# A change to a kernel

A Trainium2 kernel in raw Bass. Each change is traced through the code before it is run; then its result is given, and at the end why.

## The inputs

From the reference program:

~~~python
D_MODEL = 1024
BATCH = 1
SEQ = 256
DEPTH = 1
CHUNK = 64
N_ATTN_HEADS = 8
HEAD_DIM = 64
D_ATTN = N_ATTN_HEADS * HEAD_DIM
D_LRU = D_MODEL - D_ATTN
N_LRU_BLOCKS = 8
LRU_BLOCK = D_LRU // N_LRU_BLOCKS
CONV_WIDTH = 4
LRU_C = 8.0
N_IDX_HEADS = 8
IDX_DIM = 64
TOPK_MAX = 256
Q_BLOCK = 128
NUM_BUCKETS = 32
MAX_DISTANCE = 128
D_FF = 2816
N_MOD = 9
EPS = 1e-6
SPLIT_SIZES = (D_ATTN, D_ATTN, D_ATTN, N_IDX_HEADS * IDX_DIM, IDX_DIM, N_IDX_HEADS, D_LRU, D_LRU)
D_IN = sum(SPLIT_SIZES)
DEPTH_2 = 2
HGRN_WIDTH = D_MODEL // 4
HGRN_HEADS = HGRN_WIDTH // HEAD_DIM
HGRN_KEY_DIM = HEAD_DIM
HGRN_VAL_DIM = HEAD_DIM
HGRN_KEY_WIDTH = HGRN_HEADS * HGRN_KEY_DIM
HGRN_CHUNK = 64
ATTN_WIDTH = 3 * D_MODEL // 8
ATTN_HEADS = ATTN_WIDTH // HEAD_DIM
DILATED_PAIRS = ((128, 1), (512, 4), (2048, 16))
ATTN_BLOCK = 128
MAX_DISTANCE_2 = 2048
SSM_WIDTH = D_MODEL - HGRN_WIDTH - ATTN_WIDTH
SSM_HEADS = SSM_WIDTH // HEAD_DIM
SSM_GROUPS = 2
SSM_STATE = 128
SSM_CONV = 4
def setup_inputs(seed=0):
    out = dict(first_inputs(seed))
    for name, value in second_inputs(seed + 1).items():
        if name != "x":
            out[name + "_2"] = value
    return out
def setup_inputs(seed=0):
    import zlib
    import numpy as np
    out = dict(_drawn_inputs(seed))
    spreads = {}
    factors = {'lru_conv_b': 3.131,
     'lru_b_a': 8.0,
     'lru_b_i': 8.0,
     'hgrn_norm_w_2': 8.0,
     'q_norm_w_2': 8.0,
     'k_norm_w_2': 8.0,
     'rel_bias_2': 5.023,
     'ssm_conv_b_2': 3.081,
     'ssm_d_2': 8.0,
     'ssm_norm_w_2': 3.837,
     'ffn_norm_w_2': 8.0,
     'peer_w_query_2': 3.271,
     'peer_sub_keys_2': 3.271,
     'peer_down_2': 3.576,
     'peer_up_2': 3.219}
    for name, (base, spread) in spreads.items():
        noise = np.random.default_rng([zlib.crc32(name.encode()), seed]).standard_normal(out[name].shape)
        drawn = base * np.exp(spread * noise) if base else spread * noise
        out[name] = jnp.asarray(drawn.astype(out[name].dtype))
    for name, factor in factors.items():
        out[name] = (out[name] * factor).astype(out[name].dtype)
    return out
~~~

## The kernel

This version passes the check below. Parts that the changes do not touch are left out, as marked.

~~~python
import numpy as np
import concourse.bass as bass
from concourse import mybir
F32 = mybir.dt.float32
F32R = mybir.dt.float32r
BF16 = mybir.dt.bfloat16
F16 = mybir.dt.float16
U32 = mybir.dt.uint32
ACT = mybir.ActivationFunctionType
ALU = mybir.AluOpType
AX = mybir.AxisListType.X
P = 128
T = 256
# ... lines 14 to 20 left out
NSPLIT = 3
LO0 = HI0 + NSPLIT * 4096
HT0 = LO0 + NSPLIT * 4096
S0 = HT0 + 16384
# ... lines 25 to 57 left out
NORM = {s: n for n, s in enumerate(STAGES)}
# ... lines 59 to 84 left out
    def inc(self, name, what):
        return self.step(name, what, 1)
# ... lines 87 to 91 left out
    def late(self, *events):
        most = {}
        for what in events:
            if what in self.value:
                name, n = self.value[what]
                most[name] = max(n, most.get(name, 0))
            else:
                assert not self.final, what
        out = []
        for name, n in most.items():
            if self.passed.get(name, 0) < n:
                self.passed[name] = n
                out.append((self.sem(name), n))
        return out
class Counted:
    def then_inc(self, sem, n):
        return self
class Counting:
    def wait_ge(self, sem, n):
        pass
# ... lines 112 to 119 left out
class Program:
    def __init__(self, nc, ctx, ins, out):
        self.nc, self.ctx, self.ins, self.out = nc, ctx, ins, out
        self.k = Book(nc, ctx)
        self.nt = 0
        self.ident = self.sb("ident", [P, 128], F32, CONST0)
        self.ones = self.sb("ones", [P, 128], F32, CONST0 + 512)
        self.bigI = self.sb("bigI", [P, 128], BF16, CONST0 + 1024)
        self.iota = self.sb("iota", [P, 128, 2], BF16, CONST0 + 1280)
        small = CONST0 + 1792
        self.small = small
        self.raw = [self.sb("raw", [P, 2, 1024], F32, o) for o in RING + OPEN + MORE]
        self.whi = self.sb("whi", [P, NSPLIT, 1024], F32R, HI0)
# ... lines 133 to 138 stand in the diff
        self.v1 = a("v1", [P, NV1])
        self.mod = a("mod", [P, 72])
        self.cb = a("cb", [P, D])
        self.lc = a("lc", [P, 8])
        self.lc_sp = a("sp", [P, 7, 4])
        self.mhalf = self.sb("mhalf", [P, 16], F32, small)
        self.st = self.sb("st", [P, 2, 2, 3], F32, small + 64)
        self.norms = self.sb("norms", [P, 4, 8], F32, small + 128)
        self.xn = [self.sb("xn", [P, D], F32, o) for o in (HT0 + 8192, HT0)]
        self.md = self.sb("md", [P, 24], F32, A0 - 96)
        self.bias = []
# ... lines 150 to 159 left out
    def sb(self, name, shape, dt, off):
        size = int(np.prod(shape[1:])) * (2 if dt in (BF16, F16) else 4)
        assert BASE + off + size <= BASE + END, (name, off, size)
        self.nt += 1
        return self.nc.alloc_sbuf_tensor_at(f"{name}_{self.nt}", list(shape), dt, offset=BASE + off)
    def area(self, start, end=END):
        at = [start]
        def place(name, shape, dt=F32):
            size = int(np.prod(shape[1:])) * (2 if dt in (BF16, F16) else 4)
            t = self.sb(name, shape, dt, at[0])
# ... lines 170 to 176 left out
    def stream(self):
        i, ada = self.ins, self.ins["w_ada"]
        self.units, self.kinds, self.slots, self.parts = [], [], [], []
        def unit(src, kind):
# ... lines 181 to 184 left out
            for half in range({"w": 2, "pad": 1, "ada": 0}[kind]):
                self.parts[u].append(len(self.slots))
                self.slots.append((u, half))
# ... lines 188 to 205 left out
        for l in range(2):
            for name in ("w_in2", "w_out2", "w_query", "down", "up"):
# ... lines 208 to 211 left out
        self.place, self.before, held = [], [], {}
# ... lines 213 to 220 left out
        for u, kind in enumerate(self.kinds):
# ... lines 222 to 224 left out
    def load(self, e, upto):
        k = self.k
        while self.loaded < upto:
# ... lines 228 to 236 left out
            if len(RING) <= r < len(RING + OPEN):
                for h in range(2):
                    w = slice(1024 * h, 1024 * h + 1024)
# ... lines 240 to 244 left out
    def raw_of(self, i):
        u, half = self.slots[i]
        return self.raw[self.place[u]][:, half, :]
    def hi(self, e, upto):
        k = self.k
        while self.n_hi <= min(upto, len(self.slots) - 1):
            i = self.n_hi
            u, half = self.slots[i]
            for w in k.late(("raw", u, half), *([("used", i - NSPLIT)] if i >= NSPLIT else [])):
                e.wait_ge(*w)
            e.activation(self.whi[:, i % NSPLIT, :], self.raw_of(i), ACT.Copy, bias=0.0,
                         scale=1.0).then_inc(*k.inc("w_hi", ("hi", i)))
            self.n_hi += 1
    def lo(self, e, upto, pool=False):
        k = self.k
        while self.n_lo <= min(upto, len(self.slots) - 1):
# ... lines 261 to 266 left out
            if (i in ON_POOL) == pool:
                n = i % NSPLIT
                for w in k.late(("hi", i)):
                    e.wait_ge(*w)
                e.tensor_tensor(self.wlo[:, n, :], self.raw_of(i), self.whi[:, n, :].bitcast(F32),
# ... lines 272 to 283 left out
        e.matmul(out, lh, rh, start=first, stop=False)
        e.matmul(out, lh, rl, start=False, stop=False)
        return e.matmul(out, ll, rh, start=False, stop=stop)
    def chan(self, e, i, n, out, m=128, ahead=False):
        k, hi, lo = self.k, self.whi[:, i % NSPLIT, :], self.wlo[:, i % NSPLIT, :]
        for c in range(8):
            s = slice(c * 128, c * 128 + m)
# ... lines 291 to 296 stand in the diff
    def chan_pair(self, e, i, n, outs, banks):
        k, one = self.k, banks[0] == banks[1]
        for a, b in ((0, 0), (1, 0), (0, 1)):
            for c in range(8):
                s, h = slice(c * 128, c * 128 + 128), (self.HH, self.HL)[b]
                for j in range(2):
                    first, stop = (a, b, c) == (0, 0, 0), (a, b, c) == (0, 1, 7)
                    for w in k.late((("hi", "lo")[a], i + j), (("hh", "hl")[b], n, c),
                                    *(self.free[banks[j]] if first else [])):
                        e.wait_ge(*w)
                    part = (self.whi, self.wlo)[a][:, (i + j) % NSPLIT, :]
                    t = e.matmul(outs[j], part[:, s], h[:, c, :], start=first and not (j and one),
                                 stop=stop and (j == 1 or not one))
        t.then_inc(*k.inc("pe_used", ("used", i)))
        k.same(("used", i + 1), ("used", i))
    def tok_half(self, e, i, n, outs, s):
        k, hi, lo = self.k, self.whi[:, i % NSPLIT, :], self.wlo[:, i % NSPLIT, :]
        for w in k.late(("hi", i), ("lo", i)):
            e.wait_ge(*w)
        for tt in range(2):
            for kk in range(4):
                c = 4 * s + kk
                for w in k.late(("hh", n, c), ("hl", n, c)):
                    e.wait_ge(*w)
                q, v = slice(tt * 128, tt * 128 + 128), slice(kk * 256, kk * 256 + 256)
                t = self.three(e, outs[tt], (self.HH[:, c, q], self.HL[:, c, q]), (hi[:, v], lo[:, v]), c == 0 and tt == 0,
                               c == 7 and tt == 1)
        t.then_inc(*k.inc("pe_used", ("used", i)))
    def bank(self, e, *banks):
        for w in self.k.late(*[x for b in banks for x in self.free[b]]):
            e.wait_ge(*w)
    def rows_part(self, e, tag, i, hi, lo, c, need, tt, h, bank, first, stop):
        k = self.k
        wh, wl = self.whi[:, i % NSPLIT, :], self.wlo[:, i % NSPLIT, :]
        for w in k.late(("hi", i), ("lo", i), *need, *(self.free[bank] if first else [])):
            e.wait_ge(*w)
        s, v = slice(tt * 128, tt * 128 + 128), slice(h * 512, h * 512 + 512)
        c = c % hi.shape[1]
        return self.three(e, self.ps[:, bank, :], (hi[:, c, s], lo[:, c, s]), (wh[:, v], wl[:, v]), first, stop)
    def rows_main(self, e, tag, i, hi, lo, order, need, banks, j):
# ... lines 337 to 339 left out
        t.then_inc(*self.k.inc("pe_used", ("used", i + j)))
# ... lines 341 to 347 left out
    def rows_second(self, e, tag, i, hi, lo, order, need, banks):
# ... lines 349 to 351 left out
        t.then_inc(*self.k.inc("pe_used", ("used", i + n - 3)))
    def rows_third(self, e, tag, i, hi, lo, order, need, banks, h):
# ... lines 354 to 356 left out
        if h:
            t.then_inc(*self.k.inc("pe_used", ("used", i + n - 2)))
            self.k.same(("used", i + n - 1), ("used", i + n - 2))
            self.k.same((tag, "rows", 1, 1), ("used", i + n - 2))
        else:
            t.then_inc(*self.k.inc("pe_rows", (tag, "rows", 1, 0)))
    def norm_sums_act(self, e, n, tt, after=()):
        k = self.k
        for h in range(2):
            s = slice(512 * h, 512 * h + 512)
# ... lines 367 to 370 left out
    def sums_pool(self, e, what, st):
# ... lines 372 to 377 left out
        e.tensor_tensor(st[:, 2:3], st[:, 0:1], st[:, 1:2], ALU.add).then_inc(*k.inc("pool_norm", ("sum", *what)))
        for w in k.late(("sum", *what)):
# ... lines 380 to 395 left out
    def norm_scale_act(self, e, n, tt):
# ... lines 397 to 399 left out
        e.activation(self.xn[tt][:, 512:1024], self.x[:, tt, 512:1024], ACT.Copy, bias=0.0,
                     scale=self.st[:, tt, 0, 2:3]).then_inc(*k.inc("act_norm", ("xn", n, tt, 1)))
    def norm_turn(self, e, n, tt):
        k = self.k
        for c in range(8):
# ... lines 405 to 407 left out
            t = e.transpose(self.ps[:, b, at:at + 128], self.xn[tt][:, c * 128:c * 128 + 128], self.ident[:, :])
# ... lines 409 to 413 left out
    def norm_apply_act(self, e, n, gain, shift, need):
        k = self.k
        for c in range(8):
            b = c // 2
            src = self.ps[:, b, 256 * (c % 2):256 * (c % 2) + 256]
            for w in k.late(("turn", n, 1 if b == 0 else 3), *need):
                e.wait_ge(*w)
            if shift is None:
                e.activation(self.HH[:, c, :], src, ACT.Copy, bias=0.0,
                             scale=gain[:, c:c + 1]).then_inc(*k.inc("act_h", ("hh", n, c)))
            else:
                e.activation(self.HH[:, c, :], src, ACT.Identity, bias=shift[:, c:c + 1],
                             scale=gain[:, c:c + 1]).then_inc(*k.inc("act_h", ("hh", n, c)))
    def norm_apply_dve(self, e, n, gain, shift, f, need):
        k = self.k
        for b in range(4):
            for c in (2 * b, 2 * b + 1):
                src, g = self.ps[:, b, 256 * (c % 2):256 * (c % 2) + 256], gain[:, c:c + 1]
                for w in k.late(("turn", n, 1 if b == 0 else 3), ("hh", n, 2 * b + 1), *need):
                    e.wait_ge(*w)
                if shift is None:
                    e.scalar_tensor_tensor(self.HL[:, c, :], src, g, self.HH[:, c, :].bitcast(F32), ALU.mult,
                                           ALU.subtract).then_inc(*k.inc("dve_h", ("hl", n, c)))
                    k.same(("applied", n, b), ("hl", n, c))
# ... lines 438 to 441 left out
            for c in (2 * b, 2 * b + 1):
                if shift is not None and c in (1, 3, 7):
                    for w in k.late(("f", n, c), ("hh", n, c)):
                        e.wait_ge(*w)
                    e.tensor_tensor(self.HL[:, c, :], f[:, c, :], self.HH[:, c, :].bitcast(F32),
                                    ALU.subtract).then_inc(*k.inc("dve_h", ("hl", n, c)))
    def norm_apply_pool(self, e, n, f):
        k = self.k
        for c in (0, 2, 4, 5, 6):
            for w in k.late(("f", n, c), ("hh", n, c)):
                e.wait_ge(*w)
            e.tensor_tensor(self.HL[:, c, :], f[:, c, :], self.HH[:, c, :].bitcast(F32),
                            ALU.subtract).then_inc(*k.inc("pool_h", ("hl", n, c)))
# ... lines 455 to 469 left out
    def gate_pe(self, e, tag, banks, dg):
        k = self.k
        for h in range(2):
            b = banks[h]
            self.bank(e, b)
            for j in range(4):
                for w in k.late((tag, "dg", 4 * h + j)):
                    e.wait_ge(*w)
                t = e.matmul(self.ps[:, b, j * 128:j * 128 + 128], self.ones[:, :], dg[:, 4 * h + j, :], start=True, stop=True)
            t.then_inc(*k.inc("pe_gate", (tag, "gate spread", h)))
            self.free[b] = [(tag, "gb", h)]
    def gate_act(self, e, tag, banks, out):
        k = self.k
        for h in range(2):
            for w in k.late((tag, "gate spread", h)):
                e.wait_ge(*w)
            e.activation(out[:, h * 512:h * 512 + 512], self.ps[:, banks[h], :], ACT.Copy, bias=0.0,
# ... lines 487 to 500 left out
    def residual_act(self, e, n, tt, y, ready, after=()):
# ... lines 502 to 522 left out
    def add_y(self, e, n, tt, ready, after=()):
        k = self.k
        for h in range(2):
# ... lines 526 to 528 left out
            e.tensor_tensor(x, x, self.ps[:, b, :], ALU.add).then_inc(*k.inc("dve_x", ("x", n, tt, h)))
# ... lines 530 to 601 left out
    def setup_pool(self, e):
# ... lines 603 to 605 left out
        for n, (name, _, rb, oh, _, _) in enumerate(self.bias):
# ... lines 607 to 610 left out
    def setup_act(self, e):
# ... lines 612 to 617 left out
        e.activation(self.cb[:, :].rearrange("p (h n) -> p h n", h=2), self.ps[:, 6:8, :], ACT.Silu, bias=0.0,
# ... lines 619 to 624 left out
    def setup_pe(self, e):
# ... lines 626 to 628 left out
        for h in range(2):
            t = e.matmul(self.ps[:, 6 + h, :], self.ones[0:1, :], self.cb[0:1, 512 * h:512 * h + 512], start=True, stop=True)
        t.then_inc(*k.inc("pe_setup", "c spread"))
        self.free[6] = self.free[7] = ["silu"]
# ... lines 633 to 638 left out
    def setup_dve(self, e):
        k = self.k
        for h in range(2):
            w = slice(512 * h, 512 * h + 512)
# ... lines 643 to 649 left out
    def ffn_tiles(self, opens):
# ... lines 651 to 655 left out
        if opens:
            t.f, t.h = self.sb("f", [P, 8, T], F32, END - 8192), self.sb("h", [P, T], F32, END - 9216)
            t.gv = self.sb("gv", [P, 16], F32, END - 8192)
# ... lines 659 to 663 left out
        t.first, t.results, late = 8 if opens else 0, [], list(range(8 if opens else 0))
# ... lines 665 to 668 left out
        t.down = t.slot + 2 * F_CH
        return t
    def ready(self, t, c):
        return ("open", c) if c < t.first else ("used", t.slot + 2 * c + 1)
    def with_result(self, t, e, result, c):
        n = c - t.first
        late = list(range(t.first))[2 * n:2 * n + 2]
        return [lambda x=x: result(e, t, x) for x in late] + [lambda: None] * (2 - len(late))
    def opening_dve(self, e, t):
# ... lines 678 to 681 left out
        mod, bias = (x[:, 0:16].rearrange("p (a n) -> p a n", a=2) for x in (self.mod, v))
        for c in range(8):
# ... lines 684 to 696 left out
            e.tensor_scalar(self.HH[:, c, :], t.f[:, c, :], g, s, ALU.mult, ALU.add).then_inc(*k.inc("dve_h", ("hh", 0, c)))
            if c == 0:
                for w in k.late(("turn", 0, 2)):
                    e.wait_ge(*w)
                e.tensor_copy(t.f[:, 4:6, :].rearrange("p a t -> p (a t)"),
                              self.ps[:, 2, :]).then_inc(*k.inc("dve_open", ("copied", 2)))
            e.tensor_scalar(t.h[:, :], t.f[:, c, :], g, s, ALU.mult, ALU.add).then_inc(*k.inc("dve_open", ("f", 0, c)))
            for w in k.late(("f", 0, c), ("hh", 0, c)):
                e.wait_ge(*w)
            e.tensor_tensor(self.HL[:, c, :], t.h[:, :], self.HH[:, c, :].bitcast(F32),
                            ALU.subtract).then_inc(*k.inc("dve_h", ("hl", 0, c)))
            for half in range(2):
                self.lo(e, 2 * c + half)
    def opening_act(self, e, t):
        k = self.k
        def copy(b):
            for w in k.late(("turn", 0, b)):
                e.wait_ge(*w)
            e.activation(t.f[:, 2 * b:2 * b + 2, :].rearrange("p a t -> p (a t)"), self.ps[:, b, :], ACT.Copy, bias=0.0,
# ... lines 716 to 726 left out
    def opening_pe(self, e, t):
        k = self.k
        for c in range(8):
            for half in range(2):
                i = 2 * c + half
                for a, b in ((0, 0), (0, 1), (1, 0)):
                    part = (self.whi, self.wlo)[a][:, i % NSPLIT, :]
                    for j in range(8):
# ... lines 735 to 744 left out
                        elif (a, j) == (1, 7):
                            m.then_inc(*k.inc("pe_open", ("used", i)))
        for q in range(8):
            self.free[q] = [("u", t.tag, q)]
    def ffn_result_act(self, e, t, c):
# ... lines 750 to 754 left out
        e.activation(t.g[:, r, :], self.ps[:, b, 0:T], ACT.Silu, bias=0.0, scale=1.0).then_inc(*k.inc("act_ffn", ("g", t.tag, c)))
        if at:
            self.ffn_part_act(e, t, t.results[at - 1])
    def ffn_part_act(self, e, t, c):
# ... lines 759 to 761 left out
        e.activation(t.AH[:, c, :], t.u[:, r, :], ACT.Copy, bias=0.0, scale=1.0).then_inc(*k.inc("act_ffn", ("ah", t.tag, c)))
    def ffn_result_dve(self, e, t, c):
# ... lines 764 to 768 left out
        e.tensor_tensor(t.u[:, r, :], t.g[:, r, :], self.ps[:, b, T:2 * T], ALU.mult).then_inc(*k.inc("dve_ffn", ("u", t.tag, c)))
# ... lines 770 to 777 left out
    def bias_rows_pe(self, e, n):
# ... lines 779 to 782 left out
        e.matmul(self.ps[0:heads, 4 + n, :], rb[:, :], oh[:, :], start=True, stop=True).then_inc(*k.inc("pe_bias", ("bias ps", n)))
        self.free[4 + n] = [("bias br", n)]
    def bias_rows_act(self, e, n):
# ... lines 786 to 788 left out
        e.activation(br[:, :], self.ps[0:heads, 4 + n, :], ACT.Copy, bias=0.0, scale=1.0).then_inc(*k.inc("act_bias", ("bias br", n)))
# ... lines 790 to 943 left out
        k, PS = self.k, self.ps
# ... lines 945 to 1073 left out
    def mixer1_pe(self, e):
        k, t, PS = self.k, self.m1, self.ps
# ... lines 1076 to 1142 left out
        def proj(r):
# ... lines 1144 to 1146 left out
            if r == 4:
# ... lines 1148 to 1154 left out
                m.then_inc(*k.inc("pe_index", (tag, "wi ps")))
# ... lines 1156 to 1178 left out
    def mixer1_act(self, e):
        k, t, PS = self.k, self.m1, self.ps
# ... lines 1181 to 1198 left out
        def lru(r):
# ... lines 1200 to 1221 left out
            if r == 15:
# ... lines 1223 to 1227 left out
                e.activation(t.GG[:, :, :], t.GG[:, :, :], ACT.Gelu_apprx_tanh, bias=0.0,
                             scale=1.0).then_inc(*k.inc("act_lru", (tag, "gelu")))
# ... lines 1230 to 1278 left out
        def proj(r):
            if r == 0:
# ... lines 1281 to 1283 left out
                e.activation(t.KI[:, :], PS[:, 4, 0:T], ACT.Copy, bias=0.0, scale=1.0).then_inc(*k.inc("act_proj", (tag, "ki")))
                e.activation(t.QI[:, 0, :], PS[:, 5, 0:T], ACT.Copy, bias=0.0, scale=0.125).then_inc(*k.inc("act_proj", (tag, "qi", 0)))
                self.hi(e, t.slot + 4)
            if r == 4:
                for w in k.late((tag, "wi ps")):
                    e.wait_ge(*w)
                e.activation(t.wxt[:, :], PS[0:8, 1, 0:T], ACT.Copy, bias=0.0, scale=8 ** -0.5).then_inc(*k.inc("act_proj", (tag, "wi")))
# ... lines 1291 to 1313 left out
    def mixer1_dve(self, e):
        k, t, PS = self.k, self.m1, self.ps
# ... lines 1316 to 1366 left out
        def lru(r):
# ... lines 1368 to 1385 left out
            if r == 18:
# ... lines 1387 to 1394 left out
                e.tensor_tensor(t.E2[:, 0:2, :], t.E2[:, 0:2, :], t.E2[:, 2:4, :], ALU.add).then_inc(*k.inc("dve_lru", (tag, "lru half")))
                for w in k.late((tag, "lru half")):
                    e.wait_ge(*w)
                e.tensor_tensor(t.E2[:, 0, :], t.E2[:, 0, :], t.E2[:, 1, :], ALU.add).then_inc(*k.inc("dve_lru", (tag, "lru sum")))
# ... lines 1399 to 1523 left out
    def lower_bound_dve(self, e):
# ... lines 1525 to 1538 left out
        e.tensor_tensor(w[:, 0:2], w[:, 2:4], w[:, 4:6], ALU.add).then_inc(*k.inc("dve_lb", ("lb", "sum")))
# ... lines 1540 to 1598 left out
    def half(self, x, lev, j):
# ... lines 1600 to 1606 left out
    def mixer2_pe(self, e, t):
        k, PS, n, tag = self.k, self.ps, t.n, t.tag
# ... lines 1609 to 1627 left out
        def products(lev):
# ... lines 1629 to 1631 left out
            for par in range(2):
# ... lines 1633 to 1636 left out
                if H == 128:
                    bank = PS[:, b, :].rearrange("p (j n) -> p j n", n=128)
# ... lines 1639 to 1641 left out
                else:
                    N = 64 if H else 128
                    bank = PS[:, b, 0:4 * N].rearrange("p (j n) -> p j n", n=N)
# ... lines 1645 to 1733 left out
        def out(chunks, need):
            for c, col, b in chunks:
# ... lines 1736 to 1740 left out
                m.then_inc(*k.inc("pe_attn", (tag, "mix turned", c)))
# ... lines 1742 to 1765 left out
    def mixer2_act(self, e, t):
        k, PS, n, tag, l = self.k, self.ps, t.n, t.tag, t.l
        self.norm_apply_act(e, n, self.norms[:, l, :], None, ["norms"])
        def evict(what, need, out, src, func=ACT.Copy, scale=1.0):
# ... lines 1770 to 1772 left out
        def proj(r):
            i = t.slot + 1 + r
            if r == 0:
                self.hi(e, t.slot + 2)
                for c in range(2):
                    evict((tag, "fg", c), [("used", t.slot)], t.FG[:, c * T:c * T + T], PS[:, 4 + c, 0:T], ACT.Sigmoid)
# ... lines 1779 to 1783 left out
            if r in t.chans:
                (name, c), b = t.chans[r], (r - 1) % 2
                if name == "q":
                    evict((tag, "q", c), [("used", i)], t.QQ[:, c * T:c * T + T], PS[:, b, 0:T], scale=0.125)
                if name == "dt":
                    evict((tag, "dt", 0), [("used", i)], t.dtT[:, :], PS[0:6, b, 0:T])
                if name == "xr":
                    evict((tag, "xr", c), [("used", i)], t.XR[:, c, :], PS[:, b, 0:T])
            if 12 <= r < 27 and r % 2 == 0:
                name, b, need = t.toks[(r - 11) // 2], (r - 11) // 2 % 2, [("used", i)]
# ... lines 1794 to 1810 left out
        def decays(lev):
# ... lines 1812 to 1815 left out
            e.activation(self.half(eb, lev, 0), self.half(t.SF[:, :], lev, 0), ACT.Exp, bias=0.0,
# ... lines 1817 to 1819 left out
            e.activation(self.half(eb, lev, 1), self.half(t.PF[:, :], lev, 1), ACT.Exp, bias=0.0,
                         scale=1.0).then_inc(*k.inc("act_hgrn", (tag, "eb", lev, 1)))
        def hgrn(r):
# ... lines 1823 to 1826 left out
            if r == 12:
                for par in range(2):
# ... lines 1829 to 1831 left out
                    e.activation(t.AX[:, par, :, :], src, ACT.Copy, bias=0.0,
# ... lines 1833 to 1840 left out
        def mamba(r):
# ... lines 1842 to 1847 left out
            if r == 14:
                for j, (c0, c1) in enumerate(((0, 3), (3, 7))):
# ... lines 1850 to 1853 left out
            if r == 16:
                for tt in range(2):
                    for w in k.late((tag, "x turned", tt)):
                        e.wait_ge(*w)
                    e.activation(t.XS[:, tt, :], PS[:, 4 + tt, 0:384], ACT.Copy, bias=0.0,
# ... lines 1859 to 1866 left out
            if r in (20, 23):
                g = (r - 20) // 3
                w0 = slice(192 * g, 192 * g + 192)
# ... lines 1870 to 1874 left out
        def copies(c):
            for j, dst in enumerate((t.QN, t.KN)):
                for w in k.late((tag, "qk turned", c), (tag, "qw")):
                    e.wait_ge(*w)
                e.activation(dst[:, c, :], PS[:, 3, 256 * j:256 * j + 256], ACT.Copy, bias=0.0,
                             scale=t.qw[:, j:j + 1]).then_inc(*k.inc("act_attn", (tag, "qn", c, j)))
        def attn(r):
            for h, seg in self.heads_at(r, t):
                self.head_act(e, t, h, seg)
                if seg == 3 and h % 2:
# ... lines 1885 to 1887 left out
                    e.activation(t.MH[:, 2 + c, :], PS[:, 2, 256 * (c % 2):256 * (c % 2) + 256], ACT.Copy, bias=0.0,
                                 scale=1.0).then_inc(*k.inc("act_mh", (tag, "mh", 2 + c)))
        def out(chunks):
            for c, b in chunks:
                for w in k.late((tag, "mix turned", c)):
                    e.wait_ge(*w)
                e.activation(t.MH[:, c, :], PS[:, b, 256 * (c % 2):256 * (c % 2) + 256], ACT.Copy, bias=0.0,
# ... lines 1895 to 1908 left out
        self.close_act(e, n + 1, t.out_slot + 8, [("used", t.slot + 27)])
# ... lines 1910 to 1928 left out
    def mixer2_dve(self, e, t):
        k, PS, n, tag, l = self.k, self.ps, t.n, t.tag, t.l
# ... lines 1931 to 1945 left out
        def decays(lev):
            H = 1 << (lev - 1)
            eb, qk, half = t.EB[:, lev % 2, :], t.QK[:, lev % 2, :], self.half
            if H < 128:
                m = T // H
                end1 = half(t.PF[:, :], lev, 0)[:, :, H - 1:H].to_broadcast([P, m, H])
                end2 = half(t.PF[:, :], lev, 1)[:, :, H - 1:H].to_broadcast([P, m, H])
                for w in k.late((tag, "pf", lev - 1), (tag, "eb", lev, 0), (tag, "sf", lev - 1)):
                    e.wait_ge(*w)
                e.tensor_tensor(half(t.SF[:, :], lev, 0), half(t.SF[:, :], lev, 0), end2,
# ... lines 1956 to 1958 left out
                e.tensor_tensor(half(t.PF[:, :], lev, 1), half(t.PF[:, :], lev, 1), end1,
# ... lines 1960 to 1963 left out
            e.tensor_tensor(half(qk, lev, 0), half(eb, lev, 0), half(t.KK[:, :], lev, 0),
# ... lines 1965 to 1967 left out
            e.tensor_tensor(half(qk, lev, 1), half(eb, lev, 1), half(t.QQ[:, :], lev, 1),
                            ALU.mult).then_inc(*k.inc("dve_hgrn", (tag, "made", lev, 1)))
        def products(lev):
            H = 0 if lev == 0 else 1 << (lev - 1)
            for par in range(2):
                b = (2, 6)[lev % 2] + par
                N = 64 if H else 128
                bank = PS[:, b, 0:4 * N].rearrange("p (j n) -> p j n", n=N)
                for w in k.late((tag, "products", lev, par), (tag, "levels in"), (tag, "at", lev - 1, par)):
                    e.wait_ge(*w)
                if H >= 32:
                    for s in range(0, 128, 2 * H):
                        m = e.tensor_copy(t.AT[s:s + H, par, :, s + H:s + 2 * H], bank[s:s + H, :, s // 2:s // 2 + H])
                elif H:
                    four = lambda x: x.rearrange("p j (n a h) -> p j n a h", a=2, h=H)[:, :, :, 1, :]
                    mask = four(t.MS[:, lev, :].unsqueeze(1).to_broadcast([P, 4, 128]))
                    m = e.copy_predicated(four(t.AT[:, par, :, :]), mask, bank.rearrange("p j (n h) -> p j n h", h=H))
                else:
                    m = e.copy_predicated(t.AT[:, par, :, :], t.MS[:, 0, :].unsqueeze(1).to_broadcast([P, 4, 128]), bank)
                m.then_inc(*k.inc("dve_hgrn", (tag, "at", lev, par)))
        def hgrn(r):
            if r == 0:
                for c in range(2):
                    if l:
                        w0, lbo = slice(c * T, c * T + T), self.c2[l].lbo
# ... lines 1993 to 2018 left out
        def mamba(r):
# ... lines 2020 to 2053 left out
            if r in (20, 23):
                g = (r - 20) // 3
                b, w0 = (6, 2)[g], slice(192 * g, 192 * g + 192)
# ... lines 2057 to 2063 left out
            if r in (22, 25):
                g = (r - 22) // 3
                w0 = slice(192 * g, 192 * g + 192)
# ... lines 2067 to 2112 left out
    def mixer2_pool(self, e, t):
        k, n, tag, l = self.k, t.n, t.tag, t.l
        for w in k.late(("hh", n, 7), ("hl", n, 7)):
# ... lines 2116 to 2150 left out
    def peer_tiles(self, l):
# ... lines 2152 to 2154 left out
        t.down, t.up = t.slot + 8, t.slot + 136
        t.AST = self.sb("AST", [P, 64, T, 2], F32, AST0)
# ... lines 2157 to 2164 left out
        t.CH, t.CL = self.sb("CH", [P, 8, T], F32R, HT0), self.sb("CL", [P, 8, T], F32R, HT0 + 8192)
# ... lines 2166 to 2180 left out
    def route_at(self, p):
        if p < 10:
            return [("keys", s // 5, s % 5 + 1) for s in (2 * p, 2 * p + 1)]
        if p < 14:
            tt = (p - 10) // 2
            return [("pick", tt, 3 * (p % 2) + s) for s in range(3)]
        if p < 28:
            tt = (p - 14) // 7
            return [("pick", tt, (6, 7, 8, 9, 11, 12, 13)[(p - 14) % 7])]
        return []
    def gates_at(self, n):
# ... lines 2192 to 2201 stand in the diff
            e.wait_ge(*w)
        e.dma_start(t.SK[:, :], i[f"sub_keys_{t.l}"]).then_inc(*k.dma(f"ld_sk{t.l}", (t.tag, "sk in")))
        e.dma_start(t.WD[:, :], i["widths"]).then_inc(*k.dma(f"ld_sk{t.l}", (t.tag, "wd in")))
        e.dma_start(t.spill, self.x[:, :, :].rearrange("p a d -> p (a d)")).then_inc(*k.dma(f"x_out{t.l}", (t.tag, "spilled")))
    def peer_back_sp(self, e, t):
        k = self.k
        for w in k.late((t.tag, "scaled", 63), (t.tag, "spilled")):
            e.wait_ge(*w)
        e.dma_start(self.x[:, :, :].rearrange("p a d -> p (a d)"), t.spill).then_inc(*k.dma(f"x_out{t.l}", (t.tag, "x back")))
    def peer_pe(self, e, t):
        k, PS, n, tag = self.k, self.ps, t.n, t.tag
        self.norm_turned(n)
        def scores(q):
            tt, half = q // 2, q % 2
            for h in range(4 * half, 4 * half + 4):
# ... lines 2217 to 2221 left out
                self.free[b] = [(tag, "keys", q, 5, 7)]
            m.then_inc(*k.inc("pe_keys", (tag, "scores", q)))
        def tables(tt):
            self.bank(e, 2 + tt)
            for j, what in enumerate(("oi", "oj", "g")):
# ... lines 2227 to 2241 left out
        def query(h):
            b = h % 2 if h > 1 else 4 + h
            if h == 0:
                self.chan_pair(e, t.slot, n, [PS[:, x, 0:T] for x in (4, 5)], [4, 5])
            elif h > 1:
                self.bank(e, b)
                self.chan(e, t.slot + h, n, PS[:, b, 0:T])
            self.free[b] = [(tag, "qh", h)]
        for h in range(8):
# ... lines 2251 to 2261 stand in the diff
                tables(p // 29)
            for s in self.gates_at(p):
                gates(s)
        rows = (tag, t.up, t.CH, t.CL, range(128), lambda c: [(tag, "ch", c // 2), (tag, "cl", c // 2)], (4, 5, 6, 7))
        for p in range(62):
            for s in self.gates_at(64 + p):
# ... lines 2268 to 2279 left out
    def parts_need(self, t, p):
        if p < 2:
            return [(t.tag, "scaled", 31), ("half", t.up - 1)]
        return [(t.tag, "scaled", 31 if p < 32 else 63), ("used", t.up - 1 if p < 4 else t.up + 2 * p - 7)]
    def peer_act(self, e, t):
        k, PS, n, tag = self.k, self.ps, t.n, t.tag
        self.norm_apply_act(e, n, self.norms[:, 2 + t.l, :], None, ["norms"])
        def query(h):
# ... lines 2288 to 2292 left out
            for w in k.late(("used", t.slot + max(h, 1))):
                e.wait_ge(*w)
            e.activation(t.QH[:, h, :], PS[:, b, 0:T], ACT.Copy, bias=0.0, scale=1.0).then_inc(*k.inc("act_keys", (tag, "qh", h)))
            if h == 1:
                self.hi(e, t.slot + 4)
        def pick(tt, seg):
# ... lines 2299 to 2303 left out
            if seg == 19:
                q = slice(128 * tt, 128 * tt + 128)
                for j, (o, scale) in enumerate(((t.IT, 1.0), (t.JT, 1.0), (t.GF, SCALE))):
                    for w in k.late((tag, "tables turned", tt), (tag, "spilled"), ("hl", n, 7)):
                        e.wait_ge(*w)
                    e.activation(o[:, q], PS[:, 2 + tt, 128 * j:128 * j + 128], ACT.Copy, bias=0.0,
                                 scale=scale).then_inc(*k.inc("act_keys", (tag, "table", tt, j)))
        def part(p):
            hi = t.CH[:, p % 4 * 2:p % 4 * 2 + 2, :]
            for w in k.late(*self.parts_need(t, p)):
# ... lines 2314 to 2323 stand in the diff
                part(1)
            self.hi(e, i + 4)
            late = [(tag, "keys", 3, 5, 7)] if 2 * p == t.on_keys else []
            if 2 * p == t.on_tables:
# ... lines 2328 to 2335 stand in the diff
                pick(p // 30, 19)
        for p in range(62):
            part(p + 2)
            for x in range(2):
                self.hi(e, t.up + 2 * p + x + 3)
            if p == 42 and t.l == 0:
                self.lower_bound_act(e)
        self.hi(e, t.up + 127)
        if t.l == 0:
            self.close_act(e, n + 1, t.up + 128, [("used", t.up + 123)])
    def peer_dve(self, e, t):
        k, PS, n, tag = self.k, self.ps, t.n, t.tag
        self.norm_apply_dve(e, n, self.norms[:, 2 + t.l, :], None, None, ["norms"])
        def best(what, step, src, val, ind, tmp, rows, need):
            for j, r in enumerate(rows):
# ... lines 2351 to 2371 left out
        def keys(q, seg):
            tt, half = q // 2, q % 2
            if seg:
                best((tag, "key", q), seg - 1, lambda r: PS[:, 4 + r // 4, (r % 4) * 128:(r % 4) * 128 + 128],
                     lambda r: t.SV[:, tt, r, :], lambda r: t.SI[:, tt, r, :], lambda r: t.TM[:, r % 8, :],
                     range(8 * half, 8 * half + 8), [(tag, "scores", q)] + ([(tag, "key", q - 1, 4, 7)] if q else []))
            if seg == 5:
                k.same((tag, "keys", q, 5, 7), (tag, "key", q, 4, 7))
        def eight(x):
            return x.rearrange("p (h k) -> p h k", k=16)
        def count(tt, what, starts, c, first):
            acc, pos = eight(t.AC[:, tt, :]), t.PF[:, tt, :, :]
            for j in range(first, first + 5):
                tmp = eight(t.T1[:, tt, j % 2, :])
                for w in k.late((tag, "step", tt), (*what, "sum", j - 2), (*what, "sum", -1)):
# ... lines 2387 to 2389 left out
                for w in k.late((*what, "at", j), (*what, "sum", j - 1)):
                    e.wait_ge(*w)
                e.tensor_tensor(acc, acc, tmp, ALU.add).then_inc(*k.inc("dve_pick", (*what, "sum", j)))
        def pick(tt, seg):
# ... lines 2394 to 2400 left out
            if seg == 0:
                at = 0
                for w in k.late((tag, "keys", 2 * tt + 1, 5, 7)):
# ... lines 2404 to 2443 left out
            if seg == 7:
                e.tensor_scalar(acc, f[:, :, 0, 0:1].to_broadcast([P, 8, 16]), 64.0, None,
                                ALU.mult).then_inc(*k.inc("dve_pick", (*row, "sum", -1)))
                k.same((*row, "sum", -2), (*row, "sum", -1))
            if 7 <= seg < 10:
                count(tt, row, STARTS[1:], 0, 5 * (seg - 7))
            if seg == 11:
                for w in k.late((*row, "sum", 14)):
# ... lines 2452 to 2467 left out
                e.tensor_scalar(acc, f[:, :, 1, 0:1].to_broadcast([P, 8, 16]), 0.0, None,
                                ALU.add).then_inc(*k.inc("dve_pick", (*col, "sum", -1)))
                k.same((*col, "sum", -2), (*col, "sum", -1))
            if 11 <= seg < 14:
                count(tt, col, range(1, 16), 1, 5 * (seg - 11))
            if seg == 13:
                for w in k.late((*col, "sum", 14)):
                    e.wait_ge(*w)
                e.tensor_copy(oj, acc).then_inc(*k.inc("dve_pick", (tag, "oj", tt)))
            if seg == 20:
                q = slice(128 * tt, 128 * tt + 128)
# ... lines 2479 to 2487 left out
        def build(s):
            c, half, at = s % 2, s // 32, 8 * (s % 32)
            js = slice(64 * half, 64 * half + 64)
# ... lines 2491 to 2506 left out
        def gates(s):
            b, half, at = 2 + s % 2, s // 32, 8 * (s % 32)
            c = t.AST[:, 32 * half:32 * half + 32, at:at + 8, :]
            for w in k.late((tag, "gates", s), (tag, "gelu", 32 * half + 31)):
                e.wait_ge(*w)
            e.tensor_tensor(c, c, PS[:, b, :].rearrange("p (t j a) -> p j t a", a=2, j=32),
# ... lines 2513 to 2518 stand in the diff
                e.wait_ge(*w)
            e.scalar_tensor_tensor(lo, t.AST[:, p, :, :].rearrange("p t a -> p a t"), 1.0 / SCALE, hi.bitcast(F32), ALU.mult,
                                   ALU.subtract).then_inc(*k.inc("dve_parts", (tag, "cl", p)))
        for h in range(8):
            self.lo(e, t.slot + (2 if h == 0 else 4 if h == 1 else h + 3))
        for p in range(64):
            i = t.down + 2 * p
            self.lo(e, i + 3)
            if p == 63:
# ... lines 2528 to 2533 stand in the diff
                pick(p // 31, 20)
            if p == 31:
                build(0)
                build(1)
            for s in self.gates_at(p):
                gates(s)
# ... lines 2540 to 2548 left out
        if t.l == 0:
            self.close_dve(e, n + 1, t.up + 128, lambda tt, h: (tag, "rows", tt, h), [(tag, "x back")])
        else:
            for tt in range(2):
                self.add_y(e, n + 1, tt, lambda h: (tag, "rows", tt, h), [(tag, "x back")])
# ... lines 2554 to 2557 left out
    def sync(self, e):
        k = self.k
        k.engine("sync")
        self.loaded = 0
        self.setup_sp(e)
        self.load(e, 22)
        self.constants_sp(e)
        self.load(e, 63)
        self.mixer1_sp(e)
        self.load(e, 86)
# ... lines 2568 to 2574 stand in the diff
            self.peer_sp(e, self.pr[l])
            self.load(e, back)
            self.peer_back_sp(e, self.pr[l])
            if l == 0:
                self.c2_sp(e, 1)
        self.load(e, len(self.units))
        o = self.out.rearrange("a (t p) d -> p (a t) d", p=P)
# ... lines 2582 to 2584 left out
        for h in range(2):
            v = slice(512 * h, 512 * h + 512)
# ... lines 2587 to 2625 left out
        self.free = [[] for _ in range(8)]
# ... lines 2627 to 2693 left out
def lay(inputs):
# ... lines 2695 to 2713 left out
    ch = lambda n, c: slice(n + 128 * c, n + 128 * c + 128)
    dup = slice(ki, ki + 64)
    pieces = [[dup, dup]] + [ch(n, c) for n in (qi, xl, gl) for c in range(4)]
    pieces += [slice(vv, vv + 256), slice(vv + 256, vv + 512)]
# ... lines 2718 to 2723 left out
    for n, name in enumerate(("lru_w_a", "lru_w_i")):
        for g in range(8):
            r = slice(64 * (g % 2), 64 * (g % 2) + 64)
# ... lines 2727 to 2737 left out
    for l in range(2):
        w = a["w_in_2"][l]
        at = [0] + [int(n) for n in np.cumsum([256, 256, 256, 256, 384, 384, 384, 384, 896, 6])]
        hq, hf, hi, hg, aq, ak, av, sz, sx, sd = at[:10]
        pieces = [ch(hf, c) for c in range(2)] + [ch(hq, c) for c in range(2)] + [slice(sd, sd + 6)]
        pieces += [ch(sx, c) for c in range(7)] + [slice(sz + 128, sz + 384), slice(av + 256, av + 512)]
        pieces += [slice(hg, hg + 256)] + [[ch(aq, c), ch(ak, c)] for c in range(3)]
        pieces += [slice(hi, hi + 256), slice(av, av + 256)]
# ... lines 2746 to 2790 left out
~~~

## The check

Each version is built for the chip and then run in the instruction-level simulator with its race detector on. The run must end, and the outputs must be finite and agree with the reference within bounds. A version can fail by a data race, a semaphore race, a deadlock, NaN or inf, wrong values, a read of memory that it has not written, or a refusal by the build. The simulator fills memory that was never written with NaN and refuses most reads of bytes that still belong to an earlier tile.

## Change 1, to the kernel above

~~~diff
--- before.py
+++ after.py
@@ -133,6 +133,7 @@
         self.wlo = self.sb("wlo", [P, NSPLIT, 1024], F32R, LO0)
         self.HH = self.sb("HH", [P, 8, T], F32R, HT0)
         self.HL = self.sb("HL", [P, 8, T], F32R, HT0 + 8192)
+        self.HT = self.sb("HT", [P, 2, 8, T], F32R, HT0)
         self.x = self.sb("x", [P, 2, D], F32, X0)
         self.ps = ctx.enter_context(nc.psum_tensor("ps", [P, 8, 512], F32))
         a = self.area(W0)
@@ -291,6 +292,21 @@
             for w in k.late(("hi", i), ("lo", i), ("hh", n, c), ("hl", n, c)):
                 e.wait_ge(*w)
             t = self.three(e, out, (hi[:, s], lo[:, s]), (self.HH[:, c, :], self.HL[:, c, :]), c == 0, c == 7)
+            if ahead and c == 3:
+                t.then_inc(*k.inc("pe_used", ("half", i)))
+        t.then_inc(*k.inc("pe_used", ("used", i)))
+    def chan_wide(self, e, i, n, bank, ahead=False):
+        k, hi, lo = self.k, self.whi[:, i % NSPLIT, :], self.wlo[:, i % NSPLIT, :]
+        out = self.ps[:, bank, :]
+        for c in range(8):
+            s = slice(c * 128, c * 128 + 128)
+            for w in k.late(("hi", i), ("lo", i), ("hh", n, c), ("hl", n, c)):
+                e.wait_ge(*w)
+            if c == 7:
+                e.matmul(out[:, 0:T], lo[:, s], self.HH[:, c, :], start=False, stop=False)
+            t = e.matmul(out.rearrange("p (a t) -> p a t", a=2), hi[:, s], self.HT[:, :, c, :], start=c == 0, stop=c == 7)
+            if c < 7:
+                t = e.matmul(out[:, 0:T], lo[:, s], self.HH[:, c, :], start=False, stop=False)
             if ahead and c == 3:
                 t.then_inc(*k.inc("pe_used", ("half", i)))
         t.then_inc(*k.inc("pe_used", ("used", i)))
@@ -2192,10 +2208,9 @@
         if 32 <= n < 63:
             s = n - 32 + (n > 47)
             return [s, s + 1] if n == 47 else [s]
-        if 64 <= n < 94:
-            s = n - 32 + (n > 74) + (n > 84)
-            return [s, s + 1] if n in (74, 84) else [s]
-        return []
+        return [n - 31] if 63 <= n < 95 else []
+    def down_bank(self, p):
+        return 0 if p % 2 == 0 else 2 if p < 12 else 4
     def peer_sp(self, e, t):
         k, i = self.k, self.ins
         for w in k.late(*[("x", t.n, tt, h) for tt in range(2) for h in range(2)]):
@@ -2251,11 +2266,11 @@
             query(h)
         scores(0)
         for p in range(64):
-            b, i = p % 2, t.down + 2 * p
-            self.bank(e, b)
-            self.chan(e, i, n, PS[:, b, 0:T])
-            self.chan(e, i + 1, n, PS[:, b, T:2 * T], ahead=p == 63)
-            self.free[b] = [(tag, "gelu", p)]
+            b, i = self.down_bank(p), t.down + 2 * p
+            for x in range(2):
+                self.bank(e, b + x)
+                self.chan_wide(e, i + x, n, b + x, ahead=x == 1 and p == 63)
+                self.free[b + x] = [(tag, "sum", p)]
             if p in (1, 4, 6):
                 scores((1, 4, 6).index(p) + 1)
             if p in (22, 29):
@@ -2314,10 +2329,15 @@
                 e.wait_ge(*w)
             e.activation(hi, t.AST[:, p, :, :].rearrange("p t a -> p a t"), ACT.Copy, bias=0.0,
                          scale=1.0 / SCALE).then_inc(*k.inc("act_parts", (tag, "ch", p)))
+        def gelu(p):
+            a = t.AST[:, p, :, :]
+            for w in k.late((tag, "sum", p)):
+                e.wait_ge(*w)
+            e.activation(a, a, ACT.Gelu_apprx_tanh, bias=0.0, scale=1.0).then_inc(*k.inc("act_down", (tag, "gelu", p)))
         for h in range(8):
             query(h)
         for p in range(64):
-            b, i = p % 2, t.down + 2 * p
+            b, i = self.down_bank(p), t.down + 2 * p
             self.hi(e, i + 3)
             if p == 63:
                 part(0)
@@ -2328,8 +2348,12 @@
                 late = [(tag, "tables", 0), (tag, "tables", 1)]
             for w in k.late(("used", i + 1), *late):
                 e.wait_ge(*w)
-            e.activation(t.AST[:, p, :, :].rearrange("p t a -> p a t"), PS[:, b, :].rearrange("p (a t) -> p a t", a=2),
-                         ACT.Gelu_apprx_tanh, bias=0.0, scale=1.0).then_inc(*k.inc("act_down", (tag, "gelu", p)))
+            e.activation(t.AST[:, p, :, :].rearrange("p t a -> p a t"), PS[:, b:b + 2, T:2 * T], ACT.Copy, bias=0.0,
+                         scale=1.0).then_inc(*k.inc("act_down", (tag, "second half", p)))
+            if p:
+                gelu(p - 1)
+            if p == 63:
+                gelu(p)
             if p in (11, 13):
                 pick(p // 13, 5)
             if p in (23, 30):
@@ -2513,6 +2537,11 @@
                             ALU.mult).then_inc(*k.inc("dve_gates", (tag, "scaled", s)))
             if s + 2 < 64:
                 build(s + 2)
+        def down_sum(p):
+            b, a = self.down_bank(p), t.AST[:, p, :, :].rearrange("p t a -> p a t")
+            for w in k.late((tag, "second half", p)):
+                e.wait_ge(*w)
+            e.tensor_tensor(a, a, PS[:, b:b + 2, 0:T], ALU.add).then_inc(*k.inc("dve_sums", (tag, "sum", p)))
         def part(p):
             hi, lo = (x[:, p % 4 * 2:p % 4 * 2 + 2, :] for x in (t.CH, t.CL))
             for w in k.late((tag, "ch", p), *self.parts_need(t, p)):
@@ -2528,6 +2557,7 @@
                 part(0)
                 part(1)
             self.lo(e, i + 4)
+            down_sum(p)
             for kind, q, seg in self.route_at(p):
                 (keys if kind == "keys" else pick)(q, seg)
             if p in (24, 31):
@@ -2568,7 +2598,7 @@
         for w in k.late(*[("x", 2, tt, h) for tt in range(2) for h in range(2)]):
             e.wait_ge(*w)
         self.c2_sp(e, 0)
-        for l, (mix, keys, back) in enumerate(((123, 141, 239), (273, 291, 389))):
+        for l, (mix, keys, back) in enumerate(((123, 141, 240), (273, 291, 390))):
             self.load(e, mix)
             self.mixer2_sp(e, self.m2[l])
             self.load(e, keys)
~~~

### Trace

1. The hunks in order.
- `HT`, [P, 2, 8, T] F32R at HT0, a second name over `HH` and `HL`.
- `chan_wide`: one 512-column matmul and one 256-column matmul per c, into one PSUM bank, on semaphore `pe_used`.
- `gates_at`: s = 32..63 moves to n = 63..94. `down_bank` is new.
- `peer_pe`: each down slot gets its own bank, with `free` set to `("sum", p)`.
- `peer_act`: the gelu is split into a copy ("second half") and an in-place `gelu`, one trip later, both on `act_down`.
- `peer_dve`: `down_sum` on the new semaphore `dve_sums`.
- `sync`: back becomes 240 and 390.

2. `HT` size: 2*8*256*4 = 16384 bytes, and `S0 = HT0 + 16384`, so it ends exactly at S0. Block 0 is `HH` (8192 bytes) and block 1 starts at HT0+8192, which is `HL`. `HT[:, :, c, :]` is therefore HH[c] and HL[c]. Both are written as F32R by the norm, and `k.late(("hi", i), ("lo", i), ("hh", n, c), ("hl", n, c))` stands before the read. Partitions come from dim 0, and the later steps stay inside the row. The bytes are written before the first read, though under other names.

3. `chan_wide` arithmetic. Columns 0:T collect hi·HH + lo·HH, and columns T:2T collect hi·HL. The sum is the same three products as `three`. At c = 0 the wide matmul has start=True over all 512 columns, so every column is overwritten once. The lo matmul at c = 0 then adds. At c = 7 the lo matmul goes first and the wide one carries stop and `used`. 512 fp32 columns are 2 KiB, one bank, the limit the Trainium skill gives in its PSUM page. No second start falls in the open group, so `has_written` bits are not lost.

4. `half` at c = 3: t is the lo matmul issued after the wide one. Matmuls complete in program order (the Trainium skill's TensorE page), so HH[0..3] and HL[0..3] have been read by then. Parts 0 and 1 write CH and CL chunks 0..3, while c = 4..7 reads chunks 4..7 of both blocks. Disjoint bytes.

5. Banks. p = 0: 0,1; p = 1: 2,3; p = 11: 2,3; p = 12: 0,1; p = 13: 4,5; p = 63: 4,5. Query 6 and 7 leave `qh` on banks 0 and 1, and `self.bank` waits for it. Scores use 4,5 (q 0, 2) and 6,7 (q 1, 3). Keys q = 2 is s = 10..14, ending at p = 7, and bank 4 is next taken by down at p = 13 through `self.free`. Tables take bank 2 at p = 22 and bank 3 at p = 29, after down left them at p = 11. Gates take 2 and 3 from n = 32. Rows open on 4..7, and `rows_part` waits `self.free[bank]`, now `("sum", 63)`. No bank is shared unordered.

6. Reader order inside a bank pair. ACT reads `PS[:, b:b + 2, T:2 * T]` after `used i+1`. DVE reads columns 0:T after `("second half", p)`. PE reuses the pair only after `sum`. Could ACT and DVE meet in one bank? The DVE wait closes that. Trip p+1 of ACT uses the other pair.

7. AST. ACT writes AST[p], DVE adds in place, and ACT applies gelu after `("sum", p)`. Each RAW has a wait. `act_down` counts second half 0, second half 1, gelu 0, second half 2, ... from one strict-FIFO engine, so each threshold names one event. The in-place gelu(63) follows its sum, and gates wait for `gelu` 31 or 63. `down_sum` has one PSUM input and one SBUF input, which is legal for VectorE; its output is fp32 in SBUF.

8. Does the new chain close a cycle? Middle trip p = 20: PE needs sum 18. ACT hi(i+3) needs used(i), the first half of the PE trip. ACT hi(i+4) needs used(i+1). DVE `lo(e, i + 4)` follows, then `down_sum(20)` needs second half 20, which ACT issues before gelu(19), whose sum 19 is past. No cycle. p = 32: gates(0) on DVE needs gelu 31, issued by ACT in trip 32 after a copy that needs `used`, besides any `late` wait.

9. p = 63. ACT part(0) needs scaled 31 (n = 62, DVE's previous trip) and `half`, set by `ahead=x == 1 and p == 63` on slot up-1. PE slot up-1 needs its lo, issued earlier. DVE part(0) needs ch 0. Then `down_sum(63)`, gelu(63) and DVE gates(32), which waits gelu 63: all in forward order. PE gates(32) uses bank 2 after scaled 30, and build(32) came with gates(30).

10. The late waits. ACT waits keys 3 when 2*p == `t.on_keys`. Keys 3 ends in DVE trip 9, now behind `down_sum(9)`. A value putting that wait at p = 9 or lower would deadlock; from p = 10 it is safe. The same question stands for `on_tables` and the DVE trip that makes "tables". The lines setting both are left out, so the printed code shows no cycle.

11. `gates_at` ends at n = 94, s = 63, i.e. second-loop p = 30. In that trip part(32) needs scaled 63. PE does its gates first (`for s in self.gates_at(64 + p)` opens the loop). On DVE the order of gates, part and lo is in omitted lines. Gates first is safe; part first would wait on itself. The count is complete: 63→32, 64→33, 94→63, each once. build(63) comes with gates(61) at n = 92, before its use.

12. `back`. The last scaling moved one trip, from n = 93 to n = 94, and each rows trip consumes two slots, one unit. ACT's hi before part(32) reaches up+62, where before the change the corresponding scaling followed up+60. One more loaded unit, 239→240 and 389→390, matches. The extra load may wait on a later `lo`, which only delays "x back"; rows need x only at close. No cycle from SP.

13. Instruction neighbours. ACT's table pick 19 at p = 23 and 30, and DVE pick 20 at 24 and 31, follow PE tables at 22 and 29; the added copy and gelu before them need only older sums. ACT pick(…, 5) at p = 11 may need DVE route 11, whose `down_sum(11)` needs second half 11, issued earlier in that ACT trip. Closed.

14. Weighing. No printed line gives a race, a wrong sum or a missing wait. What remains is deadlock through `on_keys`, `on_tables` or the DVE order of the second loop, all unseen; and an operand check that might object to reading F32R bytes through `HT`, on which the Trainium skill does not say. The riskiest new access is the wide read of `HT`, closed by the `("hh", n, c), ("hl", n, c)` wait and by the placement of `HL` at HT0+8192. The forecast is a pass, with deadlock the nearest alternative.

Verdict before the run: it passes the check (chance of passing: 75 in 100).

### Result

The version read memory that it had not written, or went out of bounds.

~~~text
RuntimeError: Attempt to read data for sbuf tensor HT_23_71 (id: 28) accessed memory that's potentially conflicting with
  - HH_21_69 (line 165, 
~~~

## Trying a fix

The message, cut after "line 165, ", refuses a read of HT_23_71 whose bytes belong to HH_21_69. In `sb`, `self.nt` gives HH, HL and HT the suffixes 21, 22 and 23; line 165, one below its old number, is the `alloc_sbuf_tensor_at` return. The change's `self.HT = self.sb(...)` makes a third tensor over HT0. The norm writes through `self.HH` and `self.HL`; `chan_wide` then reads `self.HT[:, :, c, :]`, a tensor never written. Steps 2 and 14 saw the different names, but waits and equal addresses do not transfer ownership. Writer and reader must share one allocation: HT is allocated, HH and HL become its two blocks. This keeps every address and the wide matmul; an interleaved layout would disturb the overlap with `xn` and `CH`. No other printed read shows this slip.

~~~diff
--- before.py
+++ after.py
@@ -132,7 +132,6 @@
         self.whi = self.sb("whi", [P, NSPLIT, 1024], F32R, HI0)
         self.wlo = self.sb("wlo", [P, NSPLIT, 1024], F32R, LO0)
-        self.HH = self.sb("HH", [P, 8, T], F32R, HT0)
-        self.HL = self.sb("HL", [P, 8, T], F32R, HT0 + 8192)
         self.HT = self.sb("HT", [P, 2, 8, T], F32R, HT0)
+        self.HH, self.HL = self.HT[:, 0, :, :], self.HT[:, 1, :, :]
         self.x = self.sb("x", [P, 2, D], F32, X0)
         self.ps = ctx.enter_context(nc.psum_tensor("ps", [P, 8, 512], F32))
~~~

Norm writes and wide reads now name one tensor, with unchanged offsets and no extra space. HH and HL become access patterns, which the printed uses already slice and bitcast; a left-out use that needs a tensor handle could fail. At p = 63, CH and CL overwrite chunks 0 to 3 while HT chunks 4 to 7 are read: safe byte by byte, refused if the check takes the whole span. Unseen waits could still deadlock. A pass is likelier. Chance of passing: 73 in 100.

The patched version passed the check.

The run confirms that one shared allocation quiets the check, and that the views build; the patched version was not run on a chip. Addresses, instructions and waits are unchanged, so no part of the change is given up, and only the check is quieted. The `alloc_sbuf_tensor_at` return was line 164 before the change, so 165 is one above its old number. One clause errs: "would disturb the overlap with `xn` and `CH`". Parts 0 and 1 of `CL`, not `CH`, would meet interleaved chunks 4 and 5; the `xn` half rests on left-out `norm_turn` lines.

## Why change 1 failed

The rule that decides is in the check's own text: most reads of bytes that still belong to an earlier tile are refused, whatever the waits. Before the change, `chan` read `self.HH[:, c, :]` and `self.HL[:, c, :]`, the names under which the norm had written them.

On a chip (not run) this read should do no harm. The Trainium skill's SBUF page describes an operand as one start address with step and count pairs, without a tensor name, and the `("hh", n, c), ("hl", n, c)` waits precede the read.

The trace in hindsight. Step 2 went wrong. It worked out the layout correctly and wrote "The bytes are written before the first read, though under other names", then moved on as if byte addresses settled the matter. Three `sb` calls over one range, with writes under two names and a read under the third, showed the refusal before the run.

Step 14 returned to the spot but asked whether a check might object to "reading F32R bytes through `HT`". The name `HT` was the issue, the dtype was not. It also called the access "closed" by waits and placement, which order and locate bytes but do not change their owner.

Step 5 gives `("sum", 63)` as what rows wait for on banks 4 to 7. `down_bank` never returns 6, so that holds for banks 4 and 5 only; the run did not turn on it.

The deadlocks left open in steps 10 and 11, through `on_keys`, `on_tables` or the order of the second loop, did not occur: the patch touches none of those lines, and the patched version ran to the end.

To carry over. When a change reads live bytes through another allocation, check under which tensor name the bytes were last written. In this simulator the reader must, for most reads, use that tensor or a view of it, even when addresses and waits are right.
